# A change to a kernel

A Trainium2 kernel in raw Bass. Each change is traced through the code before it is run; then its result is given, and at the end why.

## The inputs

From the reference program:

~~~python
D_MODEL = 2048
BATCH = 1
SEQ = 256
DEPTH = 2
N_A_LAYERS = DEPTH // 2
N_B_LAYERS = DEPTH - N_A_LAYERS
POOL_WINDOWS = (2, 4, 8, 16)
N_POOL_GROUPS = len(POOL_WINDOWS)
POOL_GROUP_DIM = D_MODEL // N_POOL_GROUPS
HEAD_DIM = 128
N_HEADS = D_MODEL // HEAD_DIM
Q_BLOCK = 128
N_GROUPS = 4
EXPERTS_PER_GROUP = 4
N_EXPERTS = N_GROUPS * EXPERTS_PER_GROUP
TOP_K_IN_GROUP = 2
D_FF_EXPERT = D_MODEL // 4
EPS = 1e-6
kernel_name = "hybrid_pool_stickbreak_hmoe"
_drawn_inputs = setup_inputs
def setup_inputs(seed: int = 0) -> dict:
    key = jax.random.key(seed)
    ks = jax.random.split(key, 20)
    f32 = jnp.float32
    D, C, HD, F = D_MODEL, POOL_GROUP_DIM, HEAD_DIM, D_FF_EXPERT
    def nrm(k, shape, fan_in):
        return jax.random.normal(k, shape, f32) * fan_in ** -0.5
    def gain(k, shape):
        return 1.0 + 0.05 * jax.random.normal(k, shape, f32)
    return {
        "x": jax.random.normal(ks[0], (BATCH, SEQ, D), f32),
        "norm_mix": gain(ks[1], (DEPTH, D)),
        "norm_ffn": gain(ks[2], (DEPTH, D)),
        "pool_w": nrm(ks[3], (N_A_LAYERS, N_POOL_GROUPS, C, C), C),
        "pool_scale": gain(ks[4], (N_A_LAYERS, D)),
        "kv_norm": gain(ks[5], (D,)),
        "w_kv": nrm(ks[6], (D, 2 * D), D),
        "k_norm": gain(ks[7], (HD,)),
        "w_q": nrm(ks[8], (N_B_LAYERS, D, D), D),
        "q_norm": gain(ks[9], (N_B_LAYERS, HD)),
        "w_o": nrm(ks[10], (N_B_LAYERS, D, D), D),
        "moe_w_grp": nrm(ks[11], (DEPTH, D, N_GROUPS), D),
        "moe_b_grp": 0.01 * jax.random.normal(ks[12], (DEPTH, N_GROUPS), f32),
        "moe_w_rt": nrm(ks[13], (DEPTH, N_GROUPS, D, EXPERTS_PER_GROUP), D),
        "moe_b_rt": 0.01 * jax.random.normal(ks[14], (DEPTH, N_GROUPS, EXPERTS_PER_GROUP), f32),
        "moe_w_gate": nrm(ks[15], (DEPTH, N_EXPERTS, D, F), D),
        "moe_w_up": nrm(ks[16], (DEPTH, N_EXPERTS, D, F), D),
        "moe_w_down": nrm(ks[17], (DEPTH, N_EXPERTS, F, D), F),
    }
def setup_inputs(seed=0):
    import zlib
    import numpy as np
    out = dict(_drawn_inputs(seed))
    spreads = {}
    factors = {'k_norm': 3.891, 'q_norm': 3.918, 'moe_b_grp': 5.177, 'moe_b_rt': 4.401}
    for name, (base, spread) in spreads.items():
        noise = np.random.default_rng([zlib.crc32(name.encode()), seed]).standard_normal(out[name].shape)
        drawn = base * np.exp(spread * noise) if base else spread * noise
        out[name] = __import__('jax').numpy.asarray(drawn.astype(out[name].dtype))
    for name, factor in factors.items():
        out[name] = (out[name] * factor).astype(out[name].dtype)
    return out
~~~

## The kernel

This version passes the check below. Parts that the changes do not touch are left out, as marked.

~~~python
from contextlib import ExitStack
import numpy as np
import concourse.bass as bass
from concourse import mybir
F32 = mybir.dt.float32
BF16 = mybir.dt.bfloat16
I32 = mybir.dt.int32
ALU = mybir.AluOpType
ACT = mybir.ActivationFunctionType
AX_X = mybir.AxisListType.X
P = 128
SEQ = 256
D = 2048
NT = SEQ // P
KD = D // P
NG = 4
# ... lines 17 to 21 left out
EXP = 16
# ... lines 23 to 25 left out
CAP = 64
NPAIR = EXP // 2
NBLK = 4
BLK = D // NBLK
SLOTS = 12
# ... lines 31 to 33 left out
BIG = 1e30
F32R = mybir.dt.float32r
ZC = SEQ + P
C_ID, C_TRI, C_ONE, C_NSUF, C_NONE, C_ADD = 0, 128, 256, 384, 512, 640
C_IOTA = C_ADD + ZC
C_RANK = C_IOTA + CAP
C_END = C_RANK + 4
BANDS = NG * 3 * P
V_MIX, V_KV, V_Q, V_FFN, V_HEAD, V_END = 0, 16, 32, 48, 80, 82
def constant_table():
    c = np.zeros((P, C_END), np.float32)
    row, col = np.arange(P)[:, None], np.arange(P)[None, :]
# ... lines 46 to 55 left out
def band_table():
    src, dst = np.arange(SEQ)[:, None], np.arange(SEQ)[None, :]
# ... lines 58 to 62 left out
def build(nc, x, norm_mix, norm_ffn, pool_w, pool_scale, kv_norm, w_kv, k_norm, w_q, q_norm, w_o,
          w_grp, b_grp, w_rt, b_rt, w_gate, w_up, w_down, table, bands, out):
    with ExitStack() as ctx:
        def sb(name, shape, dt=F32):
            return ctx.enter_context(nc.sbuf_tensor(name, shape, dt))
# ... lines 68 to 70 left out
        resid = sb("resid", [P, NT, D])
        const = sb("const", [P, C_END])
        vecs = sb("vecs", [P, V_END])
        ffn_gain = sb("ffn_gain", [P, 2, KD])
        bias = sb("bias", [P, 2, 20])
        w_route = sb("w_route", [P, 2, KD, 20])
# ... lines 77 to 80 left out
        rs_parts = sb("rs_parts", [P, NT, 3], BF16)
        rs_slot = sb("rs_slot", [CAP, 2])
        half = sb("half", [P, NT * HG])
        head_ssq = sb("head_ssq", [P, NT, HG])
# ... lines 85 to 90 stand in the diff
        def at(offset, name, shape, dt=F32):
# ... lines 92 to 102 stand in the diff
        parts = at(72 * KB, "parts", [P, 3, NT, D], BF16)
        rest = at(96 * KB, "rest", [P, NT, BLK])
        junk = at(100 * KB, "junk", [P, BLK])
        oT = at(56 * KB, "oT", [P, NH, SEQ])
# ... lines 107 to 118 left out
        hid = at(18 * KB, "hid", [CAP, FF])
        hidT = at(20 * KB, "hidT", [P, 2, KF, CAP])
        pick = at(22 * KB, "pick", [P, NT, 2, CAP], BF16)
        put = at(23 * KB, "put", [P, NT, 2, CAP])
# ... lines 123 to 134 stand in the diff
        ident = const[:, C_ID:C_ID + P]
        ones = const[:, C_ONE:C_ONE + P]
        tri = const[:, C_TRI:C_TRI + P]
        iota = const[:, C_IOTA:C_IOTA + CAP]
        rank = const[:, C_RANK:C_RANK + 4]
        ps = ctx.enter_context(nc.psum_tensor("ps", [P, 8, 512], F32))
        slot_loaded = [sem(f"slot_loaded{j}") for j in range(SLOTS)]
        slot_read = sem("slot_read")
        x_loaded = [sem(f"x_loaded{t}") for t in range(NT)]
        table_loaded = sem("table_loaded")
        band_loaded = sem("band_loaded")
        route_loaded = sem("route_loaded")
        smalls_loaded = sem("smalls_loaded")
# ... lines 148 to 152 left out
        vec_turned = sem("vec_turned")
        vec_done = sem("vec_done")
        turned = sem("turned")
        turned_out = sem("turned_out")
        xs_hi = sem("xs_hi")
        xs_lo = sem("xs_lo")
# ... lines 159 to 162 left out
        mixed_done = sem("mixed_done")
        mix_done = sem("mix_done")
        resid_added = sem("resid_added")
        dve_step = sem("dve_step")
# ... lines 167 to 170 left out
        route_mm = sem("route_mm")
        route_act = sem("route_act")
        route_dve = sem("route_dve")
        member_done = sem("member_done")
# ... lines 175 to 179 left out
        gathered = sem("gathered")
        xg_done = sem("xg_done")
# ... lines 182 to 207 left out
        stored = sem("stored")
# ... lines 209 to 213 left out
        ADD_BASE = [8, 16 + 8 * NPAIR]
# ... lines 215 to 218 left out
        TILE0_O = NG + 3 * NG
        SSQ = [2, 2 + 8, 2 + 8 + 2, 2 + 8 + 2 + 8]
        TABLES = 16 * 7
# ... lines 222 to 227 stand in the diff
            if n < START_MOE[0]:
                return unit_lo, 2 * n + 2
            if n < START_ATT:
# ... lines 231 to 242 left out
        w_up_k = w_up.rearrange("l e (k p) f -> l e p k f", p=P)
        w_kv_v = w_kv.rearrange("(k p) (b c) -> b p k c", p=P, c=BLK)
# ... lines 245 to 250 stand in the diff
        block = ctx.enter_context(nc.Block())
        @block.sync
        def _(sp):
            def load(n, src, dst=None, i=0, per=0):
                if n >= SLOTS:
                    before, value = when_read(n - SLOTS)
                    sp.wait_ge(before, value + i * per * (2 if before is unit_lo else 1))
                if n == SLOTS - 1:
                    sp.wait_ge(mixed_done, 8)
                sp.dma_start(four(n) if dst is None else dst, src).then_inc(slot_loaded[n % SLOTS], 16)
# ... lines 261 to 266 left out
            def moe(l):
# ... lines 268 to 273 left out
                sp.wait_ge(route_dve, 3 * (l + 1))
                count = sp.value_load(flags[0:1, l:l + 1], min_val=0, max_val=SEQ)
                with sp.If(count > CAP):
                    sp.wait_ge(slot_read, NPAIR * PAIR_SLOTS * (l + 1))
                    def again(e):
                        for q in range(4):
                            for h, w in enumerate((w_gate_k, w_up_k)):
                                sp.dma_start(four(2 * q + h), w[l, e, :, 4 * q:4 * q + 4, :]).then_inc(over[l]["loaded"], 16)
                            sp.dma_start(slot(8 + q), w_down_v[l, e, :, q, :]).then_inc(over[l]["loaded"], 16)
                    again(0)
                    with sp.Fori(1, EXP) as e:
                        sp.wait_ge(over[l]["down"], NT * e)
                        again(e)
# ... lines 287 to 296 stand in the diff
                    for q in range(4):
                        load(n + 4 * kind + q, src[:, 4 * q:4 * q + 4, :], None, i, SLOTS)
            group(0, START_ATT, 0)
            with sp.Fori(1, NG) as g:
                group(g, START_ATT + SLOTS, g - 1)
            for b in range(NBLK):
# ... lines 303 to 313 stand in the diff
                pool.wait_ge(ms_done, n + 1)
                nc.gpsimd.tensor_tensor(rs[:], ssq[:], half[:, 0:NT], ALU.pow).then_inc(rs_done, 1)
            def tile1_parts(l, c):
# ... lines 317 to 320 left out
                nc.gpsimd.tensor_tensor(rest[:, 1].rearrange("q (p k) -> q p k", k=KD),
                                        resid[:, 1, blk].rearrange("q (p k) -> q p k", k=KD),
                                        in_tiles(0, 1, c), ALU.subtract).then_inc(rest_done[1], 1)
                pool.wait_ge(mid_done[1], NBLK * l + c + 1)
                nc.gpsimd.tensor_tensor(in_tiles(2, 1, c), rest[:, 1].rearrange("q (p k) -> q p k", k=KD),
                                        in_tiles(1, 1, c), ALU.subtract).then_inc(lo_done[1], 1)
# ... lines 327 to 341 left out
                tile1_parts(1, c)
            inverse_rms(3)
# ... lines 344 to 364 stand in the diff
                slot_in(act, n, i, per_n)
                dst = ws[:, u % UNIT_BUFS, 0]
                if gain is None:
                    nc.scalar.activation(dst, four(n)[:, 2 * h:2 * h + 2, :], ACT.Copy).then_inc(unit_hi, 1)
                else:
                    for k in range(2):
                        last = nc.scalar.activation(dst[:, k, :], four(n)[:, 2 * h + k, :], ACT.Copy,
                                                    scale=vecs[:, gain + k:gain + k + 1])
                    last.then_inc(unit_hi, 1)
            def squares_and_first(l, c):
                act.wait_ge(resid_added, (0, ADD_O)[l] + 2 * c + 2)
# ... lines 376 to 384 left out
            def second(l, c, t):
                act.wait_ge(rest_done[t], NBLK * l + c + 1)
                nc.scalar.activation(in_tiles(1, t, c), rest[:, t].rearrange("q (p k) -> q p k", k=KD),
# ... lines 388 to 401 stand in the diff
                        nc.scalar.activation(silu_g[:, :], ps[0:CAP, b, :], ACT.Silu,
                                             scale=rs_slot[:, b:b + 1]).then_inc(silu_done, 1)
                        act.wait_ge(hid_turned, EXP * l + 2 * i + b + 1)
# ... lines 405 to 413 left out
                act.wait_ge(route_dve, 3 * (l + 1))
                count = act.value_load(flags[0:1, l:l + 1], min_val=0, max_val=SEQ)
                with act.If(count > CAP):
# ... lines 417 to 424 left out
                    act.wait_ge(over[l]["added"], 4 * NT * EXP)
                with act.Else():
                    act.nop()
            for t in range(NT):
                act.wait_ge(x_loaded[t], 16)
                if t:
# ... lines 431 to 437 stand in the diff
                act.wait_ge(turned, b + 1)
                for k in range(2):
                    last = nc.scalar.activation(xs[:, 0, 2 * b + k, :], ps[:, b, k * SEQ:(k + 1) * SEQ], ACT.Copy,
# ... lines 441 to 560 left out
        def _(dve):
            steps = [0]
            def step(ins):
                steps[0] += 1
                ins.then_inc(dve_step, 1)
                dve.wait_ge(dve_step, steps[0])
            def per_feature(gain, n, width):
                return gain.unsqueeze(2).to_broadcast([P, n, width])
            def unit(u, n, h, gain=None, i=0, per_u=0):
                dve.wait_ge(unit_hi, u + 1 + i * per_u)
                b = u % UNIT_BUFS
                src = four(n)[:, 2 * h:2 * h + 2, :]
                if gain is None:
                    nc.vector.tensor_tensor(ws[:, b, 1], src, ws[:, b, 0].bitcast(F32), ALU.subtract).then_inc(unit_lo, 1)
                else:
                    for k in range(2):
                        last = nc.vector.scalar_tensor_tensor(
                            out=ws[:, b, 1, k, :], in0=src[:, k, :], scalar=vecs[:, gain + k:gain + k + 1],
                            in1=ws[:, b, 0, k, :].bitcast(F32), op0=ALU.mult, op1=ALU.subtract)
                    last.then_inc(unit_lo, 1)
            def tile0_parts(l, c):
# ... lines 582 to 585 left out
                nc.vector.tensor_tensor(rest[:, 0].rearrange("q (p k) -> q p k", k=KD),
                                        resid[:, 0, blk].rearrange("q (p k) -> q p k", k=KD),
                                        in_tiles(0, 0, c), ALU.subtract).then_inc(rest_done[0], 1)
            def tile0_last(l, c):
                dve.wait_ge(mid_done[0], NBLK * l + c + 1)
                nc.vector.tensor_tensor(in_tiles(2, 0, c), rest[:, 0].rearrange("q (p k) -> q p k", k=KD),
                                        in_tiles(1, 0, c), ALU.subtract).then_inc(lo_done[0], 1)
            def router_rows(l, c):
                for j in range(2):
# ... lines 595 to 601 stand in the diff
                dve.wait_ge(ssq_done, SSQ[n])
                if not whole:
                    step(nc.vector.tensor_reduce(ssq[:, :], ssq_part[:, :, :], AX_X, ALU.add))
                nc.vector.tensor_scalar(ssq[:, :], ssq[:, :], 1.0 / D, EPS, ALU.mult, ALU.add).then_inc(ms_done, 1)
# ... lines 606 to 612 stand in the diff
                dve.wait_ge(rs_done, 2 * l + 2)
                step(nc.vector.tensor_copy(rs_parts[:, :, 0], rs[:, :]))
                step(nc.vector.tensor_tensor(rs_rest[:, :], rs[:, :], rs_parts[:, :, 0], ALU.subtract))
# ... lines 616 to 662 stand in the diff
                    nc.vector.tensor_tensor(pick[:, :, :, :], iota.unsqueeze(1).unsqueeze(1).to_broadcast([P, NT, 2, CAP]),
                                            mine, ALU.is_equal).then_inc(pick_done, 1)
                def make_put(i):
                    dve.wait_ge(pick_done, (NPAIR + 1) * l + i + 1)
                    nc.vector.tensor_tensor(put[:, :, :, :], pick[:, :, :, :],
                                            gate[:, :, bass.ds(2 * i, 2)].unsqueeze(3).to_broadcast([P, NT, 2, CAP]),
# ... lines 669 to 698 stand in the diff
                                                    scalar=float(CAP), in1=gate[:, :, 0:EXP], op0=ALU.is_ge, op1=ALU.mult))
                nc.vector.tensor_copy(flags[0:1, l:l + 1], most[0:1, :]).then_inc(route_dve, 1)
                with dve.Fori(0, NPAIR) as i:
                    for b in range(2):
                        dve.wait_ge(silu_done, EXP * l + 2 * i + b + 1)
                        nc.vector.scalar_tensor_tensor(out=hid[:, :], in0=ps[CAP:2 * CAP, b, :],
                                                       scalar=rs_slot[:, b:b + 1], in1=silu_g[:, :],
                                                       op0=ALU.mult, op1=ALU.mult).then_inc(hid_done, 1)
                        tokens_out(G0 + 2 * i + 2 + b, 1 - b)
                        if b == 0:
                            dve.wait_ge(put_done, (NPAIR + 1) * l + i + 1)
# ... lines 710 to 724 left out
                with dve.If(most_count > CAP):
                    dve.wait_ge(resid_added, add0 + 8 * NPAIR)
                    with dve.Fori(0, EXP) as e:
                        for t in range(NT):
                            dve.wait_ge(over[l]["silu"], NT * e + t + 1)
                            nc.vector.scalar_tensor_tensor(out=o_hid[:, :], in0=ps[:, 1, :], scalar=rs[:, t:t + 1],
                                                           in1=o_silu[:, :], op0=ALU.mult,
                                                           op1=ALU.mult).then_inc(over[l]["hid"], 1)
                            dve.wait_ge(over[l]["down"], NT * e + t + 1)
                            for c in range(NBLK):
                                rb = resid[:, t, c * BLK:(c + 1) * BLK]
                                nc.vector.scalar_tensor_tensor(
                                    out=rb, in0=ps[:, 4 + c, :], scalar=over_gate[:, t, bass.ds(e, 1)],
                                    in1=rb, op0=ALU.mult, op1=ALU.add).then_inc(over[l]["added"], 1)
                            dve.wait_ge(over[l]["added"], 4 * NT * e + 4 * t + 4)
                with dve.Else():
                    dve.nop()
# ... lines 742 to 750 stand in the diff
            for t, (lo, hi) in enumerate(((0, 2), (2, 3))):
                nc.vector.tensor_scalar(band_s[:, :, lo:hi, :], band[:, :, lo:hi, :], rs[:, t:t + 1], None,
                                        ALU.mult).then_inc(band_done, 1)
            for u in range(UNIT_BUFS):
                unit(u, u // 2, u % 2)
            for b in range(8):
                dve.wait_ge(xs_hi, b + 1)
                for k in range(2):
                    last = nc.vector.scalar_tensor_tensor(
                        out=xs[:, 1, 2 * b + k, :], in0=ps[:, b, k * SEQ:(k + 1) * SEQ],
# ... lines 761 to 766 stand in the diff
                    if u < UNIT_ATT:
                        unit(u, u // 2, u % 2)
                for t in range(NT):
                    if t == 0:
                        dve.wait_ge(tile0_done, g + 1)
                    else:
# ... lines 773 to 779 stand in the diff
                    nc.vector.tensor_tensor(rb, rb, mixed[:, t, :], ALU.add).then_inc(resid_added, 1)
                if g:
# ... lines 782 to 789 left out
            def head_squares(g, kind):
                for t in range(NT):
                    dve.wait_ge(proj_out, 6 * g + 2 * kind + t + 1)
                    dve.wait_ge(table_loaded, TABLES)
                    nc.vector.tensor_tensor(squares[:, :, :], raw[:, t], raw[:, t], ALU.mult).then_inc(sq_done, 1)
                    dve.wait_ge(sq_done, 8 * g + 4 * kind + 2 * t + 1)
                    nc.vector.tensor_reduce(head_ssq[:, t, :], squares[:, :, :], AX_X, ALU.add).then_inc(sq_done, 1)
# ... lines 797 to 882 left out
            for c in range(NBLK):
# ... lines 884 to 886 left out
                for t in range(NT):
# ... lines 888 to 892 left out
                    nc.vector.tensor_tensor(rb, rb, ps[:, 4 + t, :], ALU.add).then_inc(resid_added, 1)
# ... lines 894 to 903 left out
            moe(1)
            nc.vector.tensor_copy(most[:], ssq[:, 0:1]).then_inc(final_ready, 1)
# ... lines 906 to 912 stand in the diff
                    if first and free is not None:
                        free(t)
# ... lines 915 to 934 stand in the diff
            def route_block(l, c):
                for j in range(4):
                    if j % 2 == 0:
                        pe.wait_ge(turned_out, 8 * l + 2 * c + j // 2 + 1)
                    k = 4 * c + j
                    last = mm(ps[0:20, 6, 0:SEQ], w_route[:, l, k, :], xr[:, k, :], start=(k == 0), stop=(k == KD - 1))
                if c == NBLK - 1:
                    last.then_inc(route_mm, 1)
            def moe(l):
# ... lines 944 to 947 left out
                pe.wait_ge(hidT_done, (EXP + 1) * l + 1)
                for t in range(NT):
                    last = nc.tensor.transpose(ps[:, 7, 32 * t:32 * t + 20], logitsT[:, t * P:(t + 1) * P],
# ... lines 951 to 961 stand in the diff
                                  stop=(t == NT - 1))
                    last.then_inc(rs_gathered, 1)
                    for k in range(KD):
                        for s in range(3):
                            for t in range(NT):
# ... lines 967 to 973 stand in the diff
                    pe.wait_ge(lo_done[t], NBLK * (l + 1))
                pe.wait_ge(rs_parts_done, l + 1)
                pe.wait_ge(pick_done, PICKS + 1)
# ... lines 977 to 988 stand in the diff
                                    last = mm(ps[CAP * h:CAP * h + CAP, b, :], xg[:, b, k, :], four(n + h)[:, j, :],
                                              start=(k == 0), stop=(k == KD - 1))
# ... lines 991 to 994 left out
                        pe.wait_ge(rs_slot_done, XG + 2 * i + b + 2)
                        pe.wait_ge(put_done, PICKS + i + 1)
                        pe.wait_ge(hid_done, EXP * l + 2 * i + b + 1)
# ... lines 998 to 1002 left out
                        pe.wait_ge(hidT_done, (EXP + 1) * l + 2 * i + b + 2)
# ... lines 1004 to 1014 left out
                    pe.wait_ge(y_act, EXP * l + 2 * i + 2)
                    pe.wait_ge(y_dve, EXP * l + 2 * i + 2)
                    for m in range(8):
                        c, t = m // 2, m % 2
                        pe.wait_ge(resid_added, add0 + 8 * i + m - 1)
                        mm(ps[:, 4 + t, :], putT[:, t * P:(t + 1) * P], y_rows[:, c * BLK:(c + 1) * BLK],
                           start=True, stop=True).then_inc(mix_done, 1)
                pe.wait_ge(route_dve, 3 * (l + 1))
                count = pe.value_load(flags[0:1, l:l + 1], min_val=0, max_val=SEQ)
# ... lines 1024 to 1030 stand in the diff
                            for h in range(2):
                                for k in range(KD):
                                    last = mm(ps[:, h, :], xr[:, k, t * P:(t + 1) * P], four(2 * (k // 4) + h)[:, k % 4, :],
# ... lines 1034 to 1045 left out
                            pe.wait_ge(o["added"], 4 * NT * e + 4 * t + 4)
                with pe.Else():
                    pe.nop()
# ... lines 1049 to 1082 stand in the diff
                    route_block(0, g - 2)
            route_block(0, NBLK - 2)
            moe(0)
            pe.wait_ge(resid_added, ADD_O)
            for b in range(8):
                if b >= 6:
                    pe.wait_ge(xs_lo, 8 + b - 6 + 1)
# ... lines 1090 to 1159 left out
            def o_unit(j):
                def free(t):
# ... lines 1162 to 1205 left out
~~~

## The check

Each version is built for the chip and then run in the instruction-level simulator with its race detector on. The run must end, and the outputs must be finite and agree with the reference within bounds. A version can fail by a data race, a semaphore race, a deadlock, NaN or inf, wrong values, a read of memory that it has not written, or a refusal by the build. The simulator fills memory that was never written with NaN and refuses most reads of bytes that still belong to an earlier tile.

## Change 1, to the kernel above

~~~diff
--- before.py
+++ after.py
@@ -85,6 +85,7 @@
         head_rs = sb("head_rs", [P, NT, HG])
         flags = sb("flags", [1, 2], I32)
         most = sb("most", [P, 1])
+        counters = sb("counters", [P, 2, P], BF16)
         KB = 1024
         ARENA = -(-nc.sbuf_base // 32) * 32
         sb("arena", [P, 102 * KB // 4])
@@ -92,11 +93,11 @@
             return nc.alloc_sbuf_tensor_at(name, shape, dt, offset=ARENA + offset)
         xs = at(0, "xs", [P, 2, KD, SEQ], F32R)
         ws = at(32 * KB, "ws", [P, UNIT_BUFS, 2, 2, BLK], F32R)
-        route_rows = at(0, "route_rows", [KD, 2, 5, 4 * P])
         junk_rows = at(20 * KB, "junk_rows", [P, D])
-        band = at(72 * KB, "band", [P, NG, 3, P])
-        band_s = at(78 * KB, "band_s", [P, NG, 3, P])
-        vec_rows = at(64 * KB, "vec_rows", [V_END, P])
+        band = at(56 * KB, "band", [P, NG, 3, P])
+        band_s = at(62 * KB, "band_s", [P, NG, 3, P])
+        vec_rows = at(72 * KB, "vec_rows", [V_END, P])
+        route_rows = at(74 * KB, "route_rows", [KD, 2, 5, 4 * P])
         mixed = at(68 * KB, "mixed", [P, NT, BLK])
         scale_bc = ring[:, SLOTS - 1, :]
         xr = at(56 * KB, "xr", [P, KD, SEQ])
@@ -123,12 +124,13 @@
         putT = at(24 * KB, "putT", [P, SEQ])
         logitsT = at(25 * KB, "logitsT", [20, SEQ])
         lg = at(26 * KB, "lg", [P, NT, 20])
-        small = at(26 * KB + 256, "small", [P, 24, NT, 4])
-        prod = at(27 * KB + 256, "prod", [P, NT, 4, 4])
-        member = at(27 * KB + 512, "member", [P, NT, EXP])
+        member = at(27 * KB + 512, "member", [P, NT, EXP], BF16)
         gate = at(27 * KB + 768, "gate", [P, NT, EXP + 2])
         slot_of = at(28 * KB, "slot_of", [P, NT, EXP + 2])
         over_gate = at(28 * KB + 256, "over_gate", [P, NT, EXP])
+        route5 = at(28 * KB + 512, "route5", [P, 5, NT, 5, 4])
+        route4 = at(29 * KB + 512, "route4", [P, 3, NT, 4])
+        route1 = at(30 * KB, "route1", [P, 8, NT, 5])
         o_silu = at(32 * KB, "o_silu", [P, FF])
         o_hid = at(34 * KB, "o_hid", [P, FF])
         o_hidT = at(36 * KB, "o_hidT", [P, KF, P])
@@ -222,6 +224,8 @@
         SMALLS = 16 * 7
         def slot(n):
             return ring[:, n % SLOTS, :]
+        def turn_bank(l, c):
+            return 2 * (c % 2) if l else 0
         def four(n):
             return slot(n).rearrange("p (k c) -> p k c", k=4)
         def when_read(n):
@@ -245,6 +249,7 @@
         w_q_v = w_q[0].rearrange("(k p) (b c) -> b p k c", p=P, c=BLK)
         w_o_v = w_o[0].rearrange("(k p) (b c) -> b p k c", p=P, c=BLK)
         pool_w_v = pool_w[0].rearrange("g (k p) c -> g p k c", p=P)
+        MIX_BANKS = (4, 2)
         X_BANKS = (0, 1, 2, 3, 6, 7, 0, 1)
         def in_tiles(s, t, c):
             return parts[:, s, t, :].rearrange("q (k p) -> q p k", k=KD)[:, c * (BLK // KD):(c + 1) * (BLK // KD), :]
@@ -287,10 +292,24 @@
                     sp.wait_ge(over[l]["down"], NT * EXP)
                 with sp.Else():
                     sp.nop()
-            for t in range(NT):
-                sp.dma_start(resid[:, t, :], x[0, t * P:(t + 1) * P, :]).then_inc(x_loaded[t], 16)
-            for g in range(NG):
-                load(g, pool_w_v[g])
+            sp.dma_start(const[:], table).then_inc(table_loaded, 16)
+            for row, v in ((V_MIX, norm_mix[0]), (V_KV, kv_norm), (V_Q, norm_mix[1]), (V_FFN, norm_ffn[0]),
+                           (V_FFN + KD, norm_ffn[1])):
+                sp.dma_start(vec_rows[row:row + KD, :], v.rearrange("(k p) -> k p", p=P)).then_inc(table_loaded, 16)
+            sp.dma_start(vec_rows[V_HEAD:V_HEAD + 1, :], k_norm.rearrange("(a p) -> a p", a=1)).then_inc(table_loaded, 16)
+            sp.dma_start(vec_rows[V_HEAD + 1:V_END, :], q_norm).then_inc(band_loaded, 16)
+            load(0, pool_w_v[0])
+            for l in range(2):
+                sp.dma_start(route_rows[:, l, 0], w_grp[l].rearrange("(k p) g -> k (p g)", k=KD)).then_inc(route_loaded, 16)
+                sp.dma_start(route_rows[:, l, 1:5], w_rt[l].rearrange("g (k p) e -> k g (p e)", k=KD)).then_inc(route_loaded, 16)
+            load(1, pool_w_v[1])
+            sp.dma_start(scale_bc, pool_scale.to_broadcast([P, D])).then_inc(smalls_loaded, 16)
+            load(2, pool_w_v[2])
+            load(3, pool_w_v[3])
+            for l in range(2):
+                sp.dma_start(ffn_gain[:, l, :], norm_ffn[l].rearrange("(p k) -> p k", k=KD)).then_inc(smalls_loaded, 16)
+                sp.dma_start(bias[:, l, 0:4], b_grp[l:l + 1, :].to_broadcast([P, 4])).then_inc(smalls_loaded, 16)
+                sp.dma_start(bias[:, l, 4:20], b_rt[l:l + 1].rearrange("a g e -> a (g e)").to_broadcast([P, EXP])).then_inc(smalls_loaded, 16)
             moe(0)
             def group(g, n, i):
                 for kind, src in enumerate((w_kv_v[g], w_q_v[g], w_kv_v[g + NG])):
@@ -303,11 +322,13 @@
                 for q in range(4):
                     load(START_O + 4 * b + q, w_o_v[b, :, 4 * q:4 * q + 4, :])
             moe(1)
-            sp.wait_ge(resid_added, ADD_BASE[1] + 8 * NPAIR)
             sp.wait_ge(final_ready, 1)
-            for t in range(NT):
-                sp.dma_start(out[0, t * P:(t + 1) * P, :], resid[:, t, :]).then_inc(stored, 16)
-            sp.wait_ge(stored, 16 * NT)
+            for m in range(8):
+                c, t = m // 2, m % 2
+                sp.wait_ge(resid_added, ADD_BASE[1] + 8 * (NPAIR - 1) + m + 1)
+                sp.dma_start(out[0, t * P:(t + 1) * P, c * BLK:(c + 1) * BLK],
+                             resid[:, t, c * BLK:(c + 1) * BLK]).then_inc(stored, 16)
+            sp.wait_ge(stored, 16 * 8)
         @block.gpsimd
         def _(pool):
             def inverse_rms(n):
@@ -344,21 +365,9 @@
             tile1_parts(1, NBLK - 1)
         @block.scalar
         def _(act):
-            act.dma_start(const[:], table).then_inc(table_loaded, 16)
-            for row, v in ((V_MIX, norm_mix[0]), (V_KV, kv_norm), (V_Q, norm_mix[1]), (V_FFN, norm_ffn[0]),
-                           (V_FFN + KD, norm_ffn[1])):
-                act.dma_start(vec_rows[row:row + KD, :], v.rearrange("(k p) -> k p", p=P)).then_inc(table_loaded, 16)
-            act.dma_start(vec_rows[V_HEAD:V_HEAD + 1, :], k_norm.rearrange("(a p) -> a p", a=1)).then_inc(table_loaded, 16)
-            act.dma_start(vec_rows[V_HEAD + 1:V_END, :], q_norm).then_inc(band_loaded, 16)
+            for t in range(NT):
+                act.dma_start(resid[:, t, :], x[0, t * P:(t + 1) * P, :]).then_inc(x_loaded[t], 16)
             act.dma_start(band[:, :, :, :], bands.rearrange("p (g b q) -> p g b q", g=NG, b=3)).then_inc(band_loaded, 16)
-            for l in range(2):
-                act.dma_start(route_rows[:, l, 0], w_grp[l].rearrange("(k p) g -> k (p g)", k=KD)).then_inc(route_loaded, 16)
-                act.dma_start(route_rows[:, l, 1:5], w_rt[l].rearrange("g (k p) e -> k g (p e)", k=KD)).then_inc(route_loaded, 16)
-            act.dma_start(scale_bc, pool_scale.to_broadcast([P, D])).then_inc(smalls_loaded, 16)
-            for l in range(2):
-                act.dma_start(ffn_gain[:, l, :], norm_ffn[l].rearrange("(p k) -> p k", k=KD)).then_inc(smalls_loaded, 16)
-                act.dma_start(bias[:, l, 0:4], b_grp[l:l + 1, :].to_broadcast([P, 4])).then_inc(smalls_loaded, 16)
-                act.dma_start(bias[:, l, 4:20], b_rt[l:l + 1].rearrange("a g e -> a (g e)").to_broadcast([P, EXP])).then_inc(smalls_loaded, 16)
             def unit(u, n, h, gain=None, used=True, i=0, per_u=0, per_n=0):
                 if used:
                     act.wait_ge(unit_used, u - UNIT_BUFS + 1 + i * per_u)
@@ -388,14 +397,14 @@
                                      ACT.Copy).then_inc(mid_done[t], 1)
             def moe(l):
                 n0 = NPAIR * PAIR_SLOTS * l
-                act.wait_ge(route_mm, 3 * l + 1)
+                act.wait_ge(route_mm, 4 * l + 1)
                 nc.scalar.activation(logitsT[:, :], ps[0:20, 6, 0:SEQ], ACT.Copy).then_inc(hidT_done, 1)
                 second(l, NBLK - 1, 0)
                 second(l, NBLK - 1, 1)
                 act.wait_ge(route_dve, 3 * l + 1)
-                nc.scalar.activation(small[:, 0], small[:, 0], ACT.Exp).then_inc(route_act, 1)
+                nc.scalar.activation(route4[:, 0], route4[:, 0], ACT.Exp).then_inc(route_act, 1)
                 act.wait_ge(route_dve, 3 * l + 2)
-                nc.scalar.activation(small[:, 1, :, 0:1], small[:, 1, :, 0:1], ACT.Exp).then_inc(route_act, 1)
+                nc.scalar.activation(route1[:, 3, :, 1:5], route1[:, 3, :, 1:5], ACT.Exp).then_inc(route_act, 1)
                 with act.Fori(0, NPAIR) as i:
                     for b in range(2):
                         act.wait_ge(slot_read, n0 + SLOTS * (2 * i + b) + 8)
@@ -431,7 +440,7 @@
                     act.wait_ge(ssq_done, t)
                 nc.scalar.activation(junk_rows[:, :], resid[:, t, :], ACT.Square,
                                      accum_out=ssq[:, t:t + 1]).then_inc(ssq_done, 1)
-            act.wait_ge(vec_done, 2)
+            act.wait_ge(vec_done, 1)
             for u in range(UNIT_BUFS):
                 unit(u, u // 2, u % 2, used=False)
             for b in range(8):
@@ -595,7 +604,7 @@
                     dve.wait_ge(turned, TURN_ROUTE[l] + 2 * c + j + 1)
                     k = 4 * c + 2 * j
                     nc.vector.tensor_tensor(xr[:, k:k + 2, :],
-                                            ps[:, 2 * (c % 2) + j, :].rearrange("p (k t) -> p k t", k=2),
+                                            ps[:, turn_bank(l, c) + j, :].rearrange("p (k t) -> p k t", k=2),
                                             per_feature(vecs[:, V_FFN + KD * l + k:V_FFN + KD * l + k + 2], 2, SEQ),
                                             ALU.mult).then_inc(turned_out, 1)
             def mean_square(n, whole):
@@ -606,7 +615,6 @@
             def moe(l):
                 n0 = NPAIR * PAIR_SLOTS * l
                 add0 = ADD_BASE[l]
-                L4 = lg[:, :, 0:4]
                 router_rows(l, NBLK - 1)
                 mean_square(2 * l + 1, False)
                 tile0_parts(l, NBLK - 1)
@@ -616,47 +624,44 @@
                 step(nc.vector.tensor_copy(rs_parts[:, :, 1], rs_rest[:, :]))
                 nc.vector.tensor_tensor(rs_parts[:, :, 2], rs_rest[:, :], rs_parts[:, :, 1],
                                         ALU.subtract).then_inc(rs_parts_done, 1)
-                dve.wait_ge(route_mm, 3 * l + 2)
+                dve.wait_ge(route_mm, 4 * l + 2)
                 for t in range(NT):
                     step(nc.vector.scalar_tensor_tensor(out=lg[:, t, :], in0=ps[:, 7, 32 * t:32 * t + 20],
                                                         scalar=rs[:, t:t + 1], in1=bias[:, l, :], op0=ALU.mult,
                                                         op1=ALU.add))
-                def one(i):
-                    return small[:, i, :, 0:1]
-                def wide(i):
-                    return one(i).to_broadcast([P, NT, 4])
-                def s4(i):
-                    return small[:, i]
-                def first_best(src, top, hot, tmp):
-                    step(nc.vector.tensor_reduce(one(top), src, AX_X, ALU.max))
-                    step(nc.vector.tensor_tensor(s4(tmp), src, wide(top), ALU.is_ge))
-                    step(nc.vector.tensor_tensor(s4(tmp), s4(tmp), rank.unsqueeze(1).to_broadcast([P, NT, 4]), ALU.mult))
-                    step(nc.vector.tensor_reduce(one(tmp + 1), s4(tmp), AX_X, ALU.max))
-                    step(nc.vector.tensor_tensor(s4(hot), s4(tmp), wide(tmp + 1), ALU.is_equal))
-                GROUP, TOP_G, SEL, TOP1, HOT1, SEL2, TOP2, HOT2, T0, T1, T2, WITHIN, MSK, SUM = range(2, 16)
-                first_best(L4, TOP_G, GROUP, T0)
-                nc.vector.tensor_tensor(s4(0), L4, wide(TOP_G), ALU.subtract).then_inc(route_dve, 1)
-                step(nc.vector.tensor_tensor(prod[:, :, :, :],
-                                             lg[:, :, 4:20].rearrange("p t (g e) -> p t e g", g=NG),
-                                             s4(GROUP).unsqueeze(2).to_broadcast([P, NT, 4, 4]), ALU.mult))
-                step(nc.vector.tensor_reduce(s4(SEL), prod[:, :, :, :], AX_X, ALU.add))
-                first_best(s4(SEL), TOP1, HOT1, T0)
-                step(nc.vector.scalar_tensor_tensor(out=s4(SEL2), in0=s4(HOT1), scalar=-BIG, in1=s4(SEL),
+                LOGITS = lg[:, :, :].rearrange("p t (r e) -> p t r e", r=5)
+                HOT1, HOT2, SEL2, SCORE = (route5[:, j] for j in range(4))
+                TOP1, TOP2, BEST, DIFF, DENOM, W1, W2, SUM = (route1[:, j] for j in range(8))
+                GROUP_EXP, WITHIN, WITHIN2 = (route4[:, j] for j in range(3))
+                GROUP = HOT1[:, :, 0, :]
+                def wide(a, n=5):
+                    return a.unsqueeze(3).to_broadcast([P, NT, n, 4])
+                def first_best(src, top, hot):
+                    step(nc.vector.tensor_reduce(top, src, AX_X, ALU.max))
+                    step(nc.vector.tensor_tensor(SCORE, src, wide(top), ALU.is_ge))
+                    step(nc.vector.tensor_tensor(SCORE, SCORE, rank.unsqueeze(1).unsqueeze(1).to_broadcast([P, NT, 5, 4]),
+                                                 ALU.mult))
+                    step(nc.vector.tensor_reduce(BEST, SCORE, AX_X, ALU.max))
+                    step(nc.vector.tensor_tensor(hot, SCORE, wide(BEST), ALU.is_equal))
+                first_best(LOGITS, TOP1, HOT1)
+                nc.vector.tensor_tensor(GROUP_EXP, LOGITS[:, :, 0, :], TOP1[:, :, 0:1].to_broadcast([P, NT, 4]),
+                                        ALU.subtract).then_inc(route_dve, 1)
+                step(nc.vector.scalar_tensor_tensor(out=SEL2, in0=HOT1, scalar=-BIG, in1=LOGITS,
                                                     op0=ALU.mult, op1=ALU.add))
-                first_best(s4(SEL2), TOP2, HOT2, T0)
-                step(nc.vector.tensor_tensor(s4(MSK), s4(HOT1), s4(HOT2), ALU.add))
+                first_best(SEL2, TOP2, HOT2)
+                step(nc.vector.tensor_tensor(SCORE, HOT1, HOT2, ALU.add))
                 nc.vector.tensor_tensor(member[:, :, :].rearrange("p t (g e) -> p t g e", g=NG),
-                                        s4(GROUP).unsqueeze(3).to_broadcast([P, NT, NG, 4]),
-                                        s4(MSK).unsqueeze(2).to_broadcast([P, NT, NG, 4]), ALU.mult).then_inc(member_done, 1)
-                nc.vector.tensor_tensor(one(1), one(TOP2), one(TOP1), ALU.subtract).then_inc(route_dve, 1)
+                                        wide(GROUP, NG), SCORE[:, :, 1:5, :], ALU.mult).then_inc(member_done, 1)
+                nc.vector.tensor_tensor(DIFF, TOP2, TOP1, ALU.subtract).then_inc(route_dve, 1)
                 tile0_last(l, NBLK - 1)
                 step(nc.vector.memset(slot_of[:, :, EXP:EXP + 2], -1.0))
-                dve.wait_ge(route_mm, 3 * l + 3)
+                dve.wait_ge(route_mm, 4 * l + 3)
                 dve.wait_ge(member_done, l + 1)
                 count = ps[:, 7, 64:112].rearrange("p (t e) -> p t e", t=3)
                 step(nc.vector.scalar_tensor_tensor(out=slot_of[:, :, 0:EXP], in0=count[:, 0:2, :], scalar=1.0,
                                                     in1=member[:, :, :], op0=ALU.add, op1=ALU.mult))
                 step(nc.vector.tensor_scalar(slot_of[:, :, 0:EXP], slot_of[:, :, 0:EXP], -1.0, None, ALU.add))
+                dve.wait_ge(route_mm, 4 * l + 4)
                 step(nc.vector.tensor_reduce(most[:], count[:, 2, :], AX_X, ALU.max))
                 def make_pick(i):
                     mine = slot_of[:, :, bass.ds(2 * i, 2)].unsqueeze(3).to_broadcast([P, NT, 2, CAP])
@@ -669,30 +674,29 @@
                                             ALU.mult).then_inc(put_done, 1)
                 make_pick(0)
                 dve.wait_ge(route_act, 2 * l + 1)
-                step(nc.vector.tensor_reduce(one(SUM), s4(0), AX_X, ALU.add))
+                step(nc.vector.tensor_reduce(SUM[:, :, 0:1], GROUP_EXP, AX_X, ALU.add))
                 dve.wait_ge(route_act, 2 * l + 2)
-                step(nc.vector.tensor_scalar(one(T1), one(1), 1.0, None, ALU.add))
-                step(nc.vector.tensor_tensor(one(T1), one(T1), one(SUM), ALU.mult))
-                step(nc.vector.reciprocal(one(T0), one(T1)))
-                step(nc.vector.tensor_tensor(one(T2), one(T0), one(1), ALU.mult))
-                step(nc.vector.tensor_tensor(s4(WITHIN), s4(HOT1), wide(T0), ALU.mult))
-                step(nc.vector.tensor_tensor(s4(SEL2), s4(HOT2), wide(T2), ALU.mult))
-                step(nc.vector.tensor_tensor(s4(WITHIN), s4(WITHIN), s4(SEL2), ALU.add))
+                step(nc.vector.tensor_scalar(DENOM[:, :, 1:5], DIFF[:, :, 1:5], 1.0, None, ALU.add))
+                step(nc.vector.tensor_tensor(DENOM[:, :, 1:5], DENOM[:, :, 1:5], SUM[:, :, 0:1].to_broadcast([P, NT, 4]),
+                                             ALU.mult))
+                step(nc.vector.reciprocal(W1[:, :, 1:5], DENOM[:, :, 1:5]))
+                step(nc.vector.tensor_tensor(W2[:, :, 1:5], W1[:, :, 1:5], DIFF[:, :, 1:5], ALU.mult))
+                step(nc.vector.tensor_tensor(HOT1[:, :, 1:5, :], HOT1[:, :, 1:5, :], wide(W1[:, :, 1:5], NG), ALU.mult))
+                step(nc.vector.tensor_tensor(HOT2[:, :, 1:5, :], HOT2[:, :, 1:5, :], wide(W2[:, :, 1:5], NG), ALU.mult))
+                step(nc.vector.tensor_tensor(SCORE[:, :, 1:5, :], HOT1[:, :, 1:5, :], HOT2[:, :, 1:5, :], ALU.add))
                 step(nc.vector.memset(gate[:, :, EXP:EXP + 2], 0.0))
                 step(nc.vector.tensor_tensor(gate[:, :, 0:EXP].rearrange("p t (g e) -> p t g e", g=NG),
-                                             s4(GROUP).unsqueeze(3).to_broadcast([P, NT, NG, 4]),
-                                             s4(WITHIN).unsqueeze(2).to_broadcast([P, NT, NG, 4]), ALU.mult))
+                                             wide(GROUP, NG), SCORE[:, :, 1:5, :], ALU.mult))
                 make_put(0)
                 def tokens_out(n, b):
                     dve.wait_ge(rs_gathered, n)
                     nc.vector.tensor_reduce(rs_slot[:, b:b + 1], ps[0:CAP, b, 508:511], AX_X,
                                             ALU.add).then_inc(rs_slot_done, 1)
-                    dve.wait_ge(gathered, n)
                     for h in range(2):
-                        last = nc.vector.tensor_tensor(
+                        dve.wait_ge(gathered, 2 * n + h - 1)
+                        nc.vector.tensor_tensor(
                             xg[:, b, 8 * h:8 * h + 8, :], ps[:, 6 + h, :].rearrange("p (k s) -> p k s", k=8),
-                            per_feature(ffn_gain[:, l, 8 * h:8 * h + 8], 8, CAP), ALU.mult)
-                    last.then_inc(xg_done, 1)
+                            per_feature(ffn_gain[:, l, 8 * h:8 * h + 8], 8, CAP), ALU.mult).then_inc(xg_done, 1)
                 G0 = (EXP + 1) * l
                 tokens_out(G0 + 1, 0)
                 step(nc.vector.scalar_tensor_tensor(out=over_gate[:, :, :], in0=slot_of[:, :, 0:EXP],
@@ -742,9 +746,8 @@
             dve.wait_ge(vec_turned, 1)
             step(nc.vector.tensor_copy(vecs[:], ps[:, 4, 0:V_END]))
             step(nc.vector.tensor_scalar(vecs[:, V_END - 1:V_END], vecs[:, V_END - 1:V_END], HD ** -0.5, None, ALU.mult))
-            dve.wait_ge(vec_turned, 2)
-            nc.vector.tensor_copy(w_route[:, 0], ps[:, 6, 128:448].rearrange("p (e k) -> p k e", e=20)).then_inc(vec_done, 1)
-            nc.vector.tensor_copy(w_route[:, 1], ps[:, 7, 128:448].rearrange("p (e k) -> p k e", e=20)).then_inc(vec_done, 1)
+            nc.vector.tensor_copy(counters[:, 0, :], tri)
+            nc.vector.tensor_copy(counters[:, 1, :], ones).then_inc(vec_done, 1)
             mean_square(0, True)
             dve.wait_ge(rs_done, 1)
             dve.wait_ge(band_loaded, 32)
@@ -761,6 +764,9 @@
                         scalar=vecs[:, V_MIX + 2 * b + k:V_MIX + 2 * b + k + 1],
                         in1=xs[:, 0, 2 * b + k, :].bitcast(F32), op0=ALU.mult, op1=ALU.subtract)
                 last.then_inc(xs_lo, 1)
+            dve.wait_ge(vec_turned, 2)
+            for l in range(2):
+                nc.vector.tensor_copy(w_route[:, l], ps[:, l, 0:320].rearrange("p (e k) -> p k e", e=20)).then_inc(vec_done, 1)
             dve.wait_ge(smalls_loaded, SMALLS)
             for g in range(NG):
                 for u in (2 * g + 3, 2 * g + 4):
@@ -773,7 +779,7 @@
                         dve.wait_ge(unit_used, 2 * g + 2)
                     if g:
                         dve.wait_ge(resid_added, 2 * g + t - 1)
-                    nc.vector.tensor_tensor(mixed[:, t, :], ps[:, 4 + t, :], scale_bc[:, g * BLK:(g + 1) * BLK],
+                    nc.vector.tensor_tensor(mixed[:, t, :], ps[:, MIX_BANKS[g % 2] + t, :], scale_bc[:, g * BLK:(g + 1) * BLK],
                                             ALU.mult).then_inc(mixed_done, 1)
                     rb = resid[:, t, g * BLK:(g + 1) * BLK]
                     dve.wait_ge(mixed_done, 2 * g + t + 1)
@@ -906,7 +912,7 @@
         @block.tensor
         def _(pe):
             mm = nc.tensor.matmul
-            def unit(u, tiles, first, last_unit, free=None, i=0, per_u=0):
+            def unit(u, tiles, first, last_unit, free=None, i=0, per_u=0, bank=4):
                 pe.wait_ge(unit_lo, u + 1 + i * per_u)
                 b = u % UNIT_BUFS
                 for t in range(NT):
@@ -915,20 +921,25 @@
                     for j, k in enumerate(tiles):
                         cols = slice(t * P, (t + 1) * P)
                         for n, (px, pw) in enumerate(((0, 0), (0, 1), (1, 0))):
-                            last = mm(ps[:, 4 + t, :], xs[:, px, k, cols], ws[:, b, pw, j, :],
+                            last = mm(ps[:, bank + t, :], xs[:, px, k, cols], ws[:, b, pw, j, :],
                                       start=(first and j == 0 and n == 0), stop=(last_unit and j == 1 and n == 2))
                     if last_unit and t == 0:
                         last.then_inc(tile0_done, 1)
                 last.then_inc(unit_used, 1)
             def turn_block(l, c):
                 pe.wait_ge(resid_added, (0, ADD_O)[l] + 2 * c + 2)
-                if c > 1:
-                    pe.wait_ge(turned_out, 8 * l + 2 * (c - 2) + 2)
+                if l == 0:
+                    if c == 0:
+                        pe.wait_ge(vec_done, 3)
+                    else:
+                        pe.wait_ge(turned_out, 2 * (c - 1) + 2)
+                elif c > 1:
+                    pe.wait_ge(turned_out, 8 + 2 * (c - 2) + 2)
                 for j in range(4):
                     k = 4 * c + j
                     for t in range(NT):
                         col = (j % 2) * SEQ + t * P
-                        last = nc.tensor.transpose(ps[:, 2 * (c % 2) + j // 2, col:col + P],
+                        last = nc.tensor.transpose(ps[:, turn_bank(l, c) + j // 2, col:col + P],
                                                    resid[:, t, k * P:(k + 1) * P], ident)
                     if j % 2:
                         last.then_inc(turned, 1)
@@ -951,11 +962,12 @@
                                                const[0:20, C_ID:C_ID + 20])
                 last.then_inc(route_mm, 1)
                 pe.wait_ge(member_done, l + 1)
-                mm(ps[:, 7, 64:80], tri, member[:, 0, :], start=True, stop=True)
-                mm(ps[:, 7, 80:96], ones, member[:, 0, :], start=True, stop=False)
-                mm(ps[:, 7, 80:96], tri, member[:, 1, :], start=False, stop=True)
-                mm(ps[:, 7, 96:112], ones, member[:, 0, :], start=True, stop=False)
-                mm(ps[:, 7, 96:112], ones, member[:, 1, :], start=False, stop=True).then_inc(route_mm, 1)
+                before, every = counters[:, 0, :], counters[:, 1, :]
+                mm(ps[:, 7, 64:80], before, member[:, 0, :], start=True, stop=True)
+                mm(ps[:, 7, 80:96], every, member[:, 0, :], start=True, stop=False)
+                mm(ps[:, 7, 80:96], before, member[:, 1, :], start=False, stop=True).then_inc(route_mm, 1)
+                mm(ps[:, 7, 96:112], every, member[:, 0, :], start=True, stop=False)
+                mm(ps[:, 7, 96:112], every, member[:, 1, :], start=False, stop=True).then_inc(route_mm, 1)
                 def gather(e):
                     for t in range(NT):
                         last = mm(ps[0:CAP, e, 508:511], pick[:, t, e, :], rs_parts[:, t, :], start=(t == 0),
@@ -967,7 +979,8 @@
                                 last = mm(ps[:, 6 + k // 8, (k % 8) * CAP:(k % 8 + 1) * CAP],
                                           parts[:, s, t, k * P:(k + 1) * P], pick[:, t, e, :],
                                           start=(s == 0 and t == 0), stop=(s == 2 and t == NT - 1))
-                    last.then_inc(gathered, 1)
+                        if k % 8 == 7:
+                            last.then_inc(gathered, 1)
                 PICKS = (NPAIR + 1) * l
                 XG = (EXP + 1) * l
                 for t in range(NT):
@@ -977,12 +990,14 @@
                 gather(0)
                 with pe.Fori(0, NPAIR) as i:
                     for b in range(2):
-                        pe.wait_ge(xg_done, XG + 2 * i + b + 1)
+                        pe.wait_ge(xg_done, 2 * (XG + 2 * i + b) + 1)
                         pe.wait_ge(hidT_done, (EXP + 1) * l + 2 * i + b + 1)
                         for q in range(4):
                             n = n0 + SLOTS * b + 2 * q
                             slot_in(pe, n, i, PAIR_SLOTS)
                             slot_in(pe, n + 1, i, PAIR_SLOTS)
+                            if q == 2:
+                                pe.wait_ge(xg_done, 2 * (XG + 2 * i + b) + 2)
                             for j in range(4):
                                 k = 4 * q + j
                                 for h in range(2):
@@ -1024,7 +1039,7 @@
                 with pe.If(count > CAP):
                     o = over[l]
                     pe.wait_ge(resid_added, add0 + 8 * NPAIR)
-                    pe.wait_ge(xg_done, (EXP + 1) * (l + 1))
+                    pe.wait_ge(xg_done, 2 * (EXP + 1) * (l + 1))
                     with pe.Fori(0, EXP) as e:
                         pe.wait_ge(o["loaded"], 16 * SLOTS * e + 16 * SLOTS)
                         for t in range(NT):
@@ -1049,34 +1064,33 @@
             pe.wait_ge(table_loaded, TABLES)
             pe.wait_ge(band_loaded, 32)
             nc.tensor.transpose(ps[:, 4, 0:V_END], vec_rows[:, :], const[0:V_END, C_ID:C_ID + V_END]).then_inc(vec_turned, 1)
-            pe.wait_ge(route_loaded, 64)
-            for l in range(2):
-                for g in range(5):
-                    rows = route_rows[:, l, g].rearrange("k (p e) -> k e p", e=4)
-                    for e in range(4):
-                        c = 128 + KD * (4 * g + e)
-                        last = nc.tensor.transpose(ps[:, 6 + l, c:c + KD], rows[:, e, :], const[0:KD, C_ID:C_ID + KD])
-            last.then_inc(vec_turned, 1)
             for t in range(NT):
                 pe.wait_ge(x_loaded[t], 16)
             pe.wait_ge(band_done, 2)
             for b in range(8):
                 g = b // 2
-                if b == 6:
-                    pe.wait_ge(vec_done, 2)
                 for k in (2 * b, 2 * b + 1):
                     c = (k % 2) * SEQ
                     mm(ps[:, b, c:c + SEQ], resid[:, 0, k * P:(k + 1) * P], band_s[:, g, 0:2, :], start=True, stop=False)
                     last = mm(ps[:, b, c + P:c + SEQ], resid[:, 1, k * P:(k + 1) * P], band_s[:, g, 2, :],
                               start=False, stop=True)
                 last.then_inc(turned, 1)
+            pe.wait_ge(route_loaded, 64)
+            pe.wait_ge(xs_lo, 2)
+            for l in range(2):
+                for g in range(5):
+                    rows = route_rows[:, l, g].rearrange("k (p e) -> k e p", e=4)
+                    for e in range(4):
+                        c = KD * (4 * g + e)
+                        last = nc.tensor.transpose(ps[:, l, c:c + KD], rows[:, e, :], const[0:KD, C_ID:C_ID + KD])
+            last.then_inc(vec_turned, 1)
             pe.wait_ge(xs_lo, 8)
             for g in range(NG):
-                def added(t, g=g):
-                    if g:
-                        pe.wait_ge(resid_added, 2 * (g - 1) + t + 1)
-                unit(2 * g, (4 * g, 4 * g + 1), True, False, added)
-                unit(2 * g + 1, (4 * g + 2, 4 * g + 3), False, True)
+                def read(t, g=g):
+                    if g > 1:
+                        pe.wait_ge(mixed_done, 2 * (g - 2) + t + 1)
+                unit(2 * g, (4 * g, 4 * g + 1), True, False, read, bank=MIX_BANKS[g % 2])
+                unit(2 * g + 1, (4 * g + 2, 4 * g + 3), False, True, bank=MIX_BANKS[g % 2])
                 if g > 0:
                     turn_block(0, g - 1)
                 if g > 1:
~~~

### Trace

1. The diff, hunk by hunk.
 - New `counters` [P,2,P] BF16.
 - `band`, `band_s`, `vec_rows`, `route_rows` move in the arena.
 - `small` and `prod` go. `member` becomes BF16. `route5`, `route4`, `route1` arrive.
 - `turn_bank` and `MIX_BANKS` are new.
 - SP takes the table, vector, router and small loads; ACT takes `x` and the bands.
 - The output leaves as eight blocks.
 - `route_mm` counts 4 per layer; ACT's Exp operands are renamed; `vec_done` is 1, then 3.
 - Routing runs over 5 rows at once, with new waits.
 - `gathered` and `xg_done` count 2 per expert.
 - The `w_route` turn moves to banks 0 and 1, after the band products.
 - The mixing banks alternate, and `turn_block` gets new waits.

2. Is there an overlap in the arena? `xs` is 0 to 32 KB. With three unit buffers (units 2g+3 and 2g+4 follow the first ones), `ws` is 32 to 56. `band` is 4·3·128·4 = 6 KB, so 56 to 62; `band_s` is 62 to 68, `mixed` 68 to 72, `vec_rows` 72 to 72.5. `route_rows` is 2·5·512·4 = 20 KB, so 74 to 94. `xr` (56 to 72) overlaps the bands and `mixed`. Its blocks 0 to 2 reach 68 KB and are written after `turned` from transposes behind the last band product on PE. Block 3 is written in `moe(0)`, after mixing. `parts` (72 to 96) overlaps `route_rows`. Its first write on ACT waits for `resid_added` 2, which DVE raises after `vec_turned` 2. Both overlaps close.

3. Small routing buffers: `member` takes 64 bytes at 27K+512, `gate` 144 bytes at 27K+768, `over_gate` 128 at 28K+256. `route5` is 5·2·5·4·4 = 800 bytes from 28K+512 to 29K+288; `route4` takes 96 bytes at 29K+512; `route1` 320 bytes at 30K, below `o_silu` at 32K. The printed names do not collide; lines 107 to 118 are left out.

4. Load counts. `table_loaded`: const, five rows and k_norm make 7·16. `band_loaded`: q_norm and bands make 32, and the waits take the full 32. `route_loaded` reaches 64 and `smalls_loaded` 1+6 = 7·16. All match. The scale slot, ring slot 11, is reloaded only after `mixed_done` 8.

5. `vec_done`. The copy of `ones` raises it to 1; the copy of `tri` stands before it on DVE. `vecs` is complete before, by `step`. ACT's wait for 1 covers `vecs`; its old wait for 2 guarded `route_rows` under `xs`, which no longer overlap. The two `w_route` copies give 3, which `turn_block(0, 0)` waits for.

6. Could the moved turn deadlock? PE issues all 8 band products, waits `xs_lo` 2, transposes into banks 0 and 1, then waits `xs_lo` 8. DVE makes all 8 low parts before it waits `vec_turned` 2. Neither waits for the other in a ring. DVE's reads of banks 0 and 1 for b=0,1 are finished at `xs_lo` 2.

7. Mixing banks: g=0 uses 4,5; g=1 uses 2,3; g=2 waits `mixed_done` 1 and 2; g=3 waits 3 and 4. Turn blocks of layer 0 use banks 0 and 1: c=1 waits `turned_out` 2, c=3 waits 6. DVE reaches `router_rows` for block g-1 after adding group g. PE issues that block after the units of g, so it can progress; lines 782 to 789 are left out.

8. Routing arithmetic. `LOGITS` is [P,2,5,4]: row 0 holds the groups, rows 1 to 4 the experts. `GROUP` is row 0 of HOT1. `wide(GROUP, NG)` is [P,2,4,4]. DIFF is `route1[:, 3]`, which ACT exponentiates in columns 1:5; `GROUP_EXP` is `route4[:, 0]`. DENOM is (1+d)·sum, W1 its reciprocal, W2 is W1·d. Row 0 of HOT1 is not overwritten before `gate`. The values match the old ones. Every dependent DVE pair is separated by `step` or a semaphore wait.

9. Counters in BF16: zeros and ones are exact, both matmul operands are BF16, and sums up to 256 accumulate in fp32. Legal and exact.

10. Gather halves. For n=1, h=0 waits `gathered` 1 and reads bank 6 while PE writes bank 7; h=1 waits 2. PE needs `xg_done` 1 for k 0 to 7 and 2 at q=2, where k=8 starts. For the last trip, i=7, b=1, l=0: 31 and 32, from gather 16, whose increments are 31 and 32. Different banks for the writer and reader, so this split holds.

11. Now the count split. PE issues `mm(ps[:, 7, 80:96], before, member[:, 1, :], start=False, stop=True).then_inc(route_mm, 1)`, raising `route_mm` to 4l+3. With no wait between, it issues `mm(ps[:, 7, 96:112], every, member[:, 0, :], start=True, stop=False)` and the next one, which raises 4l+4. DVE does `dve.wait_ge(route_mm, 4 * l + 3)` and then reads `count[:, 0:2, :]`, which is `ps[:, 7, 64:96]`. The wait for 4l+4 stands only before the `most` reduction.

12. Does anything else order these? `member_done` orders both after the member write, no more. `tile0_last` and the memset only delay DVE; they are not an ordering with the two last matmuls. So a TensorE write to bank 7, partitions 0 to 127, may coincide with a VectorE read of bank 7, same partitions. The bytes differ (96:112 against 64:96). The Trainium skill's PSUM page says that a different address in the same bank and quadrant still collides, and that guarding goes by bank and quadrant. Previously `route_mm` rose once, after all five matmuls, so the pair was ordered.

13. Is the clearing by `start=True` on columns 96:112 harmful? It clears bits in the bank, not data, and the 80:96 group has ended. No wrong value comes from that.

14. Output. SP waits `final_ready` first, then `resid_added` up to ADD_BASE[1]+64, already reached. `stored` ends at 128 = 16·8. Closed.

15. Ranking. Layouts, counts and arithmetic hold, and no ring of waits appears. The one open place is bank 7 between `route_mm` 4l+3 and 4l+4: unordered PE write and DVE read of one bank, in both layers, first met in `moe(0)`. The bytes are disjoint, so the forecast rests on the detector working by bank. A race report for a PSUM bank conflict is expected.

Verdict before the run: it fails with a data race (chance of passing: 27 in 100).

### Result

The version failed with a data race.

~~~text
PsumBankConflict: PSUM bank conflict (core 0): DVE READ(ps) and the earlier PE WRITE(ps) both use PSUM bank 7, partitions 0-31, and nothing orders them: the earlier instruction is PE instruction #224 and engine DVE is only synchronized with PE instructions through #222.
Prior Instruction I-3094 :  PE Matmult out=[dt.float32@ps_set+3680:[[4096, 128], [1, 16]]] in=[dt.bfloat16@member_80_set+16:[[32, 128], [1, 16]], dt.bfloat16@counters_set+128:[[256, 128], [1, 128]]] start_tensor_calc=False stop_tensor_calc=True tile_size=(128, 128) tile_position=(0, 0)  update:S[route_mm]++1
Current Instruction I-1891 : DVE TensorScalarPtr wait:S[member_done]>=1 out=[dt.float32@slot_of_82_set:[[36, 128], [18, 2], [1, 16]]] in=[dt.float32@ps_set+3648:[[4096, 128], [1, 32]], 1, dt.bfloat16@member_80_set:[[32, 128], [1, 32]]] op0=AluOpType.add reverse0=False op1=AluOpType.mult reverse1=False apply_transpose=False is_tensor_scalar_addr=False is_scalar_tensor_tensor=True is_tensor_tensor_scan=False negate_second_output=False  update:S[dve_step]++1
~~~

## Trying a fix

Steps 11 and 12 found this: I-3094, a matmul into `ps[:, 7, 96:112]` and PE #224, is unordered with DVE's `count[:, 0:2, :]` read, synchronized through #222. Totals need another bank; bank 6 is free after `hidT_done`, and preserves the early `route_mm` count.

~~~diff
--- before.py
+++ after.py
@@ -658,10 +658,10 @@
                 dve.wait_ge(route_mm, 4 * l + 3)
                 dve.wait_ge(member_done, l + 1)
-                count = ps[:, 7, 64:112].rearrange("p (t e) -> p t e", t=3)
+                count = ps[:, 7, 64:96].rearrange("p (t e) -> p t e", t=2)
                 step(nc.vector.scalar_tensor_tensor(out=slot_of[:, :, 0:EXP], in0=count[:, 0:2, :], scalar=1.0,
                                                     in1=member[:, :, :], op0=ALU.add, op1=ALU.mult))
                 step(nc.vector.tensor_scalar(slot_of[:, :, 0:EXP], slot_of[:, :, 0:EXP], -1.0, None, ALU.add))
                 dve.wait_ge(route_mm, 4 * l + 4)
-                step(nc.vector.tensor_reduce(most[:], count[:, 2, :], AX_X, ALU.max))
+                step(nc.vector.tensor_reduce(most[:], ps[:, 6, 0:EXP], AX_X, ALU.max))
                 def make_pick(i):
                     mine = slot_of[:, :, bass.ds(2 * i, 2)].unsqueeze(3).to_broadcast([P, NT, 2, CAP])
@@ -967,6 +967,6 @@
                 mm(ps[:, 7, 80:96], every, member[:, 0, :], start=True, stop=False)
                 mm(ps[:, 7, 80:96], before, member[:, 1, :], start=False, stop=True).then_inc(route_mm, 1)
-                mm(ps[:, 7, 96:112], every, member[:, 0, :], start=True, stop=False)
-                mm(ps[:, 7, 96:112], every, member[:, 1, :], start=False, stop=True).then_inc(route_mm, 1)
+                mm(ps[:, 6, 0:EXP], every, member[:, 0, :], start=True, stop=False)
+                mm(ps[:, 6, 0:EXP], every, member[:, 1, :], start=False, stop=True).then_inc(route_mm, 1)
                 def gather(e):
                     for t in range(NT):
~~~

The early DVE read stays in bank 7 while the total matmuls write bank 6. PE already waited for ACT's logits copy there through `hidT_done`. DVE reads the totals after `route_mm` 4l+4, and `gather(0)` overwrites bank 6 only after `pick_done`, which follows that stepped read. Both layers are covered and all counts stay. The remaining risk is a second fault hidden behind this one, or an unprinted user of bank 6. Chance of passing: 85 in 100.

The patched version passed the check.

The run confirms that the simulator finds no conflict with the totals in bank 6; the patched version was not run on a chip. The patch cures the fault. It adds no wait, so the early read of columns 64:96 keeps its chance to overlap the last two matmuls, and no part of the change is given up. Another bank is not the only cure: with the wait for `route_mm` 4l+4 placed before the first read of `count`, the pair would be ordered too, but the early read would be given up.

## Why change 1 failed

The rule that decides the case is on the Trainium skill's PSUM page: accesses by two engines are to be kept apart by bank and quadrant, not by address. Before the change, `route_mm` rose once after all five matmuls, and DVE waited for that count before its first read, so that one wait ordered the pair.

The same page has a TensorE write and a VectorE read of one bank and quadrant raise `PSUM_COLLISION` (status 1004) when they coincide, with the read mostly wrong. A chip would be exposed too; whether this pair coincides there is not run.

The trace in hindsight. The forecast was right. Steps 11 and 12 decided it, and they hold. The result settles the doubt in step 15 about whether the detector goes by bank: disjoint columns did not spare the pair. The pass of the patched version supports steps 2 to 10 and 14 in the simulator only. Step 3 left lines 107 to 118 open, step 7 left lines 782 to 789 open, and step 2 inferred three unit buffers from unit numbers. Layer 1, named in step 15, has the same lines, but the report came from layer 0, so its race was never shown by a run.

To carry over. When one semaphore increment over a run of matmuls is split so that a reader can start sooner, check which PSUM bank and quadrant the matmuls after the early increment write. Disjoint columns within the bank and quadrant being read give no protection, as this message shows.
